# A change to a kernel

A Trainium2 kernel in raw Bass. Each change is traced through the code before it is run; then its result is given, and at the end why.

## The inputs

From the reference program:

~~~python
D_MODEL = 1024
BATCH = 1
SEQ = 1024
DEPTH = 1
RET_HEADS = 4
RET_DK = 64
RET_DV = 128
RET_QK = RET_HEADS * RET_DK
RET_V = RET_HEADS * RET_DV
CHUNK = 128
FOX_HEADS = 8
FOX_DH = 64
FOX_W = FOX_HEADS * FOX_DH
Q_BLOCK = 128
D_FF = -(-8 * D_MODEL // (3 * 256)) * 256
ROPE_BASE = 10000.0
EPS = 1e-6
IN_SIZES = (RET_QK, RET_QK, RET_V, RET_V, FOX_W, FOX_W, FOX_W, FOX_HEADS, D_MODEL, D_MODEL)
IN_COLS = sum(IN_SIZES)
ROPE_THETA = 10000.0
RMS_EPS = 1e-6
NEG_INF = -1e30
MLA_HEADS = 8
MLA_Q_RANK = 256
MLA_KV_RANK = 128
MLA_NOPE_DIM = 64
MLA_ROPE_DIM = 32
MLA_V_DIM = 64
MLA_QK_DIM = MLA_NOPE_DIM + MLA_ROPE_DIM
MLA_WIDTH = MLA_HEADS * MLA_V_DIM
DIL_CONFIGS = ((128, 1), (512, 4), (2048, 16))
DIL_GROUPS = len(DIL_CONFIGS)
DIL_HEADS_PER_GROUP = 8
DIL_HEAD_DIM = 64
DIL_HEADS = DIL_GROUPS * DIL_HEADS_PER_GROUP
DIL_QKV_WIDTH = DIL_HEADS * DIL_HEAD_DIM
DIL_WIDTH = DIL_HEADS_PER_GROUP * DIL_HEAD_DIM
IN_WIDTH = sum(IN_SPLITS)
def setup_inputs(seed=0):
    out = dict(first_inputs(seed))
    for name, value in second_inputs(seed + 1).items():
        if name != "x":
            out[name + "_2"] = value
    return out
def setup_inputs(seed=0):
    import zlib
    import numpy as np
    out = dict(_drawn_inputs(seed))
    spreads = {}
    factors = {'g_mix': 3.223,
     'g_ret_norm': 8.0,
     'g_fox_q': 8.0,
     'g_fox_k': 8.0,
     'g_ffn': 4.223,
     'attn_norm_g_2': 8.0,
     'b_gate_2': 22.437,
     'mla_q_norm_g_2': 8.0,
     'mla_kv_norm_g_2': 8.0,
     'final_norm_g_2': 2.669}
    for name, (base, spread) in spreads.items():
        noise = np.random.default_rng([zlib.crc32(name.encode()), seed]).standard_normal(out[name].shape)
        drawn = base * np.exp(spread * noise) if base else spread * noise
        out[name] = __import__('jax').numpy.asarray(drawn.astype(out[name].dtype))
    for name, factor in factors.items():
        out[name] = (out[name] * factor).astype(out[name].dtype)
    return out
~~~

## The kernel

This version passes the check below. Parts that the changes do not touch are left out, as marked.

~~~python
from contextlib import ExitStack
import numpy as np
import concourse.bass as bass
from concourse import mybir
F32 = mybir.dt.float32
F32R = mybir.dt.float32r
I32 = mybir.dt.int32
ACT = mybir.ActivationFunctionType
ALU = mybir.AluOpType
AX = mybir.AxisListType.X
P = 128
S = 1024
D = 1024
NT = S // P
KT = D // P
HALF = 512
D_FF = 2816
FT = D_FF // P
EPS = 1e-6
NEG = -1e30
RH = 4
MLA_SCALE = 96 ** -0.5
# ... lines 23 to 33 left out
def constants():
    c = np.zeros((P, N_CONST), np.float32)
    def put(name, a):
        at, n = CONST[name]
# ... lines 38 to 51 left out
    scale = np.empty((P, 2 * RH))
# ... lines 53 to 67 left out
def weight_units(w):
    units = []
    def unit(*blocks):
        a = np.concatenate(blocks, 1)
        units.append(np.pad(a, ((0, 0), (0, HALF - a.shape[1]))))
    def rows(a, k, c, n):
        return a[P * k:P * k + P, c:c + n]
    w1, w2 = w["w_in"][0], w["w_in_2"][0]
# ... lines 76 to 97 left out
    for c in range(FT):
        blocks = [rows(w[n][0], k, P * c, P) for n in ("w_gate", "w_up") for k in range(KT)]
        for b in range(0, 16, 4):
            unit(*blocks[b:b + 4])
    plain(w["w_down"][0], FT)
# ... lines 103 to 113 stand in the diff
    for h in range(8):
        blocks = [np.concatenate([rows(w2, k, C2[n] + 512 * g + 64 * h, 64) for n in ("q", "k")], 1)
                  for g in range(3) for k in range(KT)]
        blocks += [rows(w2, k, (C2["z_mla"] if h < 4 else C2["z_dil"]) + P * (h % 4), P) for k in range(KT)]
# ... lines 118 to 124 left out
class Line:
    def __init__(self, sem, steps, loops=False):
        self.sem, self.steps, self.per, self.loops, self.n = sem, steps, len(steps), loops, 0
        self.pos = {s: k + 1 for k, s in enumerate(steps)}
        assert len(self.pos) == self.per, "a step's name is not unique"
    def start(self, eng):
        if self.loops:
            eng.sem_inc(self.sem, self.per)
    def at(self, step, i=0):
        return i * self.per + (self.pos[step] + self.per if self.loops else self.pos[step])
    def did(self, ins, step):
        assert self.steps[self.n % self.per] == step, (step, self.steps[self.n % self.per])
        self.n += 1
        ins.then_inc(self.sem, 1)
    def wait(self, eng, step, i=0):
        eng.wait_ge(self.sem, self.at(step, i))
    def wait_before(self, eng, step, i=0):
        eng.wait_ge(self.sem, self.at(step, i) - self.per)
def flat(*parts):
    out = []
    for x in parts:
        out += [x] if isinstance(x, str) else list(x)
    return out
def build_two_blocks(nc, x, g_mix, b_forget, g_ret, g_fq, g_fk, g_ffn, pos, g_attn, b_gate,
                     g_mq, g_mkv, g_final, consts, stream, out, stop=None, dbg=None):
    root = ExitStack()
    with root:
        def sb(name, shape, dt=F32, scope=root):
            return scope.enter_context(nc.sbuf_tensor(name, shape, dt))
        def sem(name):
            return root.enter_context(nc.semaphore(name))
        def scratch(name, shape):
            return nc.dram_tensor(name, shape, F32, kind="Internal").ap()
# ... lines 158 to 163 left out
        ps = root.enter_context(nc.psum_tensor("ps", [P, 8, HALF], F32))
        raw = sb("raw", [P, 2, HALF])
        wh = sb("wh", [P, 2, HALF], F32R)
        wl = sb("wl", [P, 2, HALF], F32R)
# ... lines 168 to 171 left out
        identr = sb("identr", [P, P], F32R)
# ... lines 173 to 177 left out
        w_hi, w_split, begun = sem("w_hi"), sem("w_split"), sem("units_begun")
# ... lines 179 to 186 left out
        def use_unit(pe, u):
            pe.wait_ge(w_split, u + 3)
        def gemm_tokens(pe, units, n, u0, bank_free, line, steps, xh=hth, xl=htl, ready=None):
            last = units[-1][-1]
            for j, blocks in enumerate(units):
                use_unit(pe, u0 + j)
                for k, c in blocks:
# ... lines 194 to 196 left out
                    for t in range(NT):
                        if first:
                            bank_free(t)
                        for q, (a, b) in enumerate(((xh, wh), (xh, wl), (xl, wh))):
                            ins = nc.tensor.matmul(ps[:, t, 0:n], a[:, k, P * t:P * t + P], b[:, j % 2, c:c + n],
                                                   start=first and q == 0, stop=final and q == 2)
                            if (k, c) == blocks[0] and t == 0 and q == 0:
                                ins.then_inc(begun, 1)
                        if final:
                            line.did(ins, steps[t])
        def gemm_features(pe, blocks, u0, bank_free, line):
            for n, (ah, al, k, bank, first, step) in enumerate(blocks):
# ... lines 209 to 213 left out
                for half in range(2):
                    for q, (w, a) in enumerate(((wh, ah), (wl, ah), (wh, al))):
# ... lines 216 to 218 left out
                        if n % 4 == 0 and half == 0 and q == 0:
                            ins.then_inc(begun, 1)
                if step:
                    line.did(ins, step)
        def feature_step(pe, u, k, bank, line, step, halves=(0, 1)):
# ... lines 224 to 234 left out
        def feature_block(pe, u, bank, line, step, after=None):
# ... lines 236 to 239 left out
        class NormStage:
            def __init__(self, name, scope, gain, final=False, X=None, source=None):
# ... lines 242 to 252 left out
                lo = [[f"lo{t}.{h}" for h in range(2)] if not final else [] for t in range(NT)]
# ... lines 254 to 265 left out
            def act(self, act, tile_ready):
# ... lines 267 to 273 left out
                self.a.did(nc.scalar.activation(self.r[:, 0, :], self.ss[:, 0, :], ACT.Sqrt,
                                                scale=1.0 / D, bias=EPS), "sqrt")
# ... lines 276 to 325 left out
        class Retention:
            def __init__(self, scope):
# ... lines 328 to 367 left out
            def act(self, act):
# ... lines 369 to 399 left out
                a.did(nc.scalar.activation(self.stat[:, 1, :], self.stat[:, 0, :], ACT.Sqrt,
                                           scale=1.0 / 128, bias=EPS), "sqrt")
# ... lines 402 to 416 left out
            def dve(self, dve):
# ... lines 418 to 421 left out
                x1, x2 = z[:, :, :, 0, :], z[:, :, :, 1, :]
                T = [self.T[:, k, :].rearrange("p (t h n) -> p t h n", t=NT, h=8) for k in range(4)]
# ... lines 424 to 440 left out
                for c in range(NT):
# ... lines 442 to 445 left out
                    v.wait(dve, f"mask{c}")
                    v.did(nc.vector.tensor_tensor(self.sl[:], self.sf[:], self.sh[:], ALU.subtract), f"sl{c}")
                    if c < NT - 1:
# ... lines 449 to 456 left out
                        v.wait(dve, f"add{c}")
# ... lines 458 to 480 left out
            def pe(self, pe, u0):
# ... lines 482 to 484 left out
                gemm_tokens(pe, k8, HALF, u0 + 8, lambda t: a.wait(pe, f"z{t}"), p, [f"gv{t}" for t in range(NT)])
# ... lines 486 to 490 left out
                st = dict(h=self.sth, l=self.stl)
# ... lines 492 to 498 left out
                for c in range(NT):
# ... lines 500 to 505 left out
                    if c < NT - 1:
                        operands(c + 1)
                        if c:
                            v.wait(pe, f"add{c - 1}")
# ... lines 510 to 535 left out
        class KeyTile:
            def __init__(self, kt, at, mask=None):
                self.kt, self.at, self.mask = kt, at, mask
        class Unit:
# ... lines 540 to 546 stand in the diff
                N = self.N = self.HEADS * len(units)
                self.units = [units[n % 2] for n in range(N)]
                self.tiles = [(n, j) for n, u in enumerate(self.units) for j in range(len(u.tiles))]
                G = self.n_tiles = len(self.tiles)
                self.first = [self.tiles.index((n, 0)) for n in range(N)]
                self.last = [self.first[n] + len(u.tiles) - 1 for n, u in enumerate(self.units)]
                self.slots = range(start, G + 4)
# ... lines 554 to 563 stand in the diff
                        line += names
                    self.max_uses += self.max_guests(s)
                    for n, t in self.maxima_at(s):
                        steps_p.append(f"mx{n}.{t}")
# ... lines 568 to 580 left out
                self.a, self.v, self.p = (Line(sem(f"{name}_{e}"), x) for e, x in (("act", steps_a), ("dve", steps_v), ("pe", steps_p)))
                self.stored = sem(name + "_stored")
            def at(self, d, s):
                return [h for h in range(self.HEADS) if self.per * h + d == s]
# ... lines 585 to 593 left out
                return [n for n in range(self.N) if s == self.last[n]]
            def alloc(self, scope):
                n = self.name
                self.Vh = sb(n + "_vh", [P, NT, self.HEADS, 65], F32R, scope)
# ... lines 598 to 610 stand in the diff
                    self.max_first(pe)
                else:
                    line, _, step = self.max_uses[k - 1]
                    (self.a if line == "a" else self.v).wait(pe, step)
            def saved(self, eng):
                eng.wait_ge(self.stored, 64)
            def act(self, act):
# ... lines 618 to 630 stand in the diff
                        u = self.units[n]
                        p.wait(act, f"r{n}")
                        a.did(nc.scalar.activation(self.row(n // 2, slice(u.q0, u.q0 + HALF)), ps[0:1, self.MAX, :], ACT.Copy), f"row{n}")
                    for n in self.ended(s - 1):
                        p.wait(act, f"pv{self.last[n]}")
# ... lines 636 to 640 left out
                            v.wait(act, f"on{n}")
                            act.dma_start(heads_dram[self.branch][n // 4], self.OT[:]).then_inc(self.stored, 16)
            def dve(self, dve):
# ... lines 644 to 654 stand in the diff
                        p.wait(dve, "mx%d.%d" % due[-1])
                    for n, t in due:
                        keys, _ = self.units[n].maxima[t]
# ... lines 658 to 663 left out
                    for n in self.ended(s - 3):
# ... lines 665 to 668 left out
                        v.did(nc.vector.tensor_tensor(self.OT[64 * hh:64 * hh + 64, u.q0:u.q0 + HALF], self.OS[0:64, n % 2, :],
                                                      ps[0:64, self.OUT + n % 2, :], ALU.mult), f"on{n}")
            def pe(self, pe, u0):
# ... lines 672 to 683 stand in the diff
                        pairs = self.score_pairs(n // 2, slice(P * kt.kt, P * kt.kt + P), slice(u.q0 + kt.at, u.q0 + HALF))
# ... lines 685 to 691 stand in the diff
                        u, kt, h = self.units[n], self.units[n].tiles[j], n // 2
                        if j == 0:
                            if n >= 2:
                                v.wait(pe, f"on{n - 2}")
                            else:
# ... lines 697 to 703 stand in the diff
                        p.did(nc.tensor.matmul(ps[0:65, o, kt.at:HALF], self.Vh[:, kt.kt, h, :], lo, start=False, stop=final), f"pv{s}")
                    self.pe_prep(pe, s, u0)
                    for m, (n, t) in enumerate(self.maxima_at(s)):
                        u = self.units[n]
                        keys, mask = u.maxima[t]
# ... lines 709 to 735 left out
        class Fox(Streamed):
            MX_AT, ROW_AT, NEWTON = ((-7, -6, -5, -4), (-1, -1, -1, 0)), (-2, 4), 3
            V_BANKS = (0, 1, 6, 7)
            STEPS = (2, 0, 1, 2, 2, 2, 2, 1, 1, 1, 2)
            def __init__(self, scope):
                ts = range(NT)
                self.causal_t = sb("fox_causal_t", [P, P], F32R, scope)
                units = [self.unit(qb) for qb in (1, 0)]
                self.V_ORDER = (2, 3, 0, 1, 4, 5, 6, 7)
                def prep(s):
# ... lines 746 to 770 left out
                self.loaded, self.causal_set, self.fixed = sem("fox_loaded"), sem("fox_causal_set"), sem("fox_fixed")
            def unit(self, qb):
                tiles = [KeyTile(k, max(0, P * (k - 4 * qb)), self.causal_t[:] if k >= 4 * qb else None) for k in range(4 * qb + 4)]
                return Unit(0, HALF * qb, HALF, tiles, [(P * (4 * qb + t + 1), causal_r[:]) for t in range(4)])
# ... lines 775 to 781 left out
            def projected(self):
                return ps[:, self.PROJ:self.PROJ + 2, :].rearrange("p a b -> p (a b)")
            def v_pair(self, T, b):
                return T[:, 2 * b:2 * b + 2, 4:8, 0:64]
            def v_bank(self, b):
                return ps[:, self.V_BANKS[b], :].rearrange("p (t h d) -> p t h d", t=2, h=4)
# ... lines 788 to 795 left out
            def act_first(self, act):
                a, v, p = self.a, self.v, self.p
                act.dma_start(self.bf[:], b_forget[0].partition_broadcast(P)).then_inc(self.loaded, 16)
                for half, g in ((0, g_fq), (1, g_fk)):
                    act.dma_start(self.gcol[64 * half:64 * half + 64, :], g.rearrange("a p -> p a"), allow_slow_non_contiguous=True).then_inc(self.loaded, 16)
# ... lines 801 to 804 left out
                act.wait_ge(self.fixed, 8)
# ... lines 806 to 814 left out
            def act_prep(self, act, s):
                a, v, p = self.a, self.v, self.p
                copy = lambda out, x: nc.scalar.activation(out, x, ACT.Copy)
# ... lines 818 to 937 left out
            def project(self, pe, s, u0):
                a, v, p = self.a, self.v, self.p
                for h in range(self.HEADS):
                    o = s - (-9 if h == 1 else self.per * h - 24)
                    steps = (2,) * 8 if h == 1 else self.STEPS
                    if 0 <= o < len(steps):
                        for n in range(sum(steps[:o]), sum(steps[:o + 1])):
                            if n == 0:
                                if h:
                                    a.wait(pe, f"x.{h - 1}")
                                else:
                                    v.wait(pe, "vl3")
                            feature_step(pe, u0 + (12 + 2 * h if h else 8), n // 2, self.PROJ, p, f"g.{h}", (n % 2,))
# ... lines 951 to 1001 left out
            def __init__(self, name, scope, branches, bias):
                self.bias = bias
                self.br = branches
                self.OTh = sb(name + "_oth", [P, 8, S], F32R, scope)
                self.OTl = sb(name + "_otl", [P, 8, S], F32R, scope)
                self.M = sb(name + "_m", [P, KT, S], F32, scope)
                self.sg = sb(name + "_sg", [P, S], F32, scope)
                self.mm = sb(name + "_mm", [P, S], F32, scope)
                self.bg = sb(name + "_bg", [P, 16], F32, scope)
                self.a = Line(sem(name + "_act"), ["g0", "g1"], loops=True)
                self.v = Line(sem(name + "_dve"), ["m0", "m1", "sum"], loops=True)
                self.p = Line(sem(name + "_pe"), ["a0", "a1", "y0", "y1"], loops=True)
                self.ch, self.cl = sem(name + "_mh"), sem(name + "_ml")
                self.loaded = sem(name + "_loaded")
# ... lines 1016 to 1067 left out
            def __init__(self, scope, merge):
                self.m = merge
                self.R = sb("heads_raw", [P, 8, S], F32, scope)
                self.inn = [sem(f"heads_in{k}") for k in range(8)]
                self.hi, self.lo = sem("heads_hi"), sem("heads_lo")
# ... lines 1073 to 1086 left out
            def __init__(self, scope, merge):
                self.m = merge
                self.R = sb("gate_r", [P, 4, S], F32, scope)
                self.Z = sb("gate_z", [P, 4, S], F32, scope)
                self.inn = [sem(f"gate_in{q}") for q in range(4)]
                self.gated, self.hi, self.lo = sem("gate_gated"), sem("gate_hi"), sem("gate_lo")
# ... lines 1093 to 1114 left out
        class OutProjection:
            def __init__(self, name, norm, merge, source):
                self.norm, self.merge, self.source = norm, merge, source
                self.loaded, self.stored = sem(name + "_loaded"), sem(name + "_stored")
                self.v = Line(sem(name + "_dve"), [f"x{c}.{t}" for c in range(2) for t in range(NT)])
                self.p = Line(sem(name + "_pe"), [f"g{c}.{t}" for c in range(2) for t in range(NT)])
# ... lines 1121 to 1138 left out
        class FeedForward:
            def __init__(self, scope, norm):
                self.norm = norm
                self.FF = sb("ff", [P, FT, S], F32, scope)
                with ExitStack() as over:
                    self.g = sb("ff_gate", [P, 2, HALF * 2], F32, over)
                self.a = Line(sem("up_act"), ["s0", "s1"], loops=True)
                self.v = Line(sem("up_dve"), ["m0", "m1"], loops=True)
                self.p = Line(sem("up_pe"), ["g0", "u0", "g1", "u1"], loops=True)
# ... lines 1148 to 1173 left out
        class Down:
            def __init__(self, scope, ff, x_dram):
                self.ff, self.x_dram = ff, x_dram
                self.fh, self.fl = hth, htl
                self.X = sb("down_x", [P, NT, D], F32, scope)
                self.hi, self.lo, self.kdone = sem("down_hi"), sem("down_lo"), sem("down_kdone")
                self.full, self.added = sem("down_full"), sem("down_added")
                self.loaded, self.stored = sem("down_loaded"), sem("down_stored")
# ... lines 1182 to 1209 left out
            def pe(self, pe, u0):
                def step(i, s, c, first=False, final=False):
# ... lines 1212 to 1239 left out
        def rope(dve, line, i, prefix, x1, x2, cos, sin, t1, t2, loops=True):
# ... lines 1241 to 1251 left out
        class Latent:
            def __init__(self, scope, scope_ct):
# ... lines 1254 to 1265 left out
                self.a = Line(sem("lat_act"), flat("cos", "sin", [f"z{t}" for t in ts], "sq", "sqrt0", "sqrt1", ["th" + x for x in tr]))
                self.v = Line(sem("lat_dve"), flat(
                    "pf", "ang", "r0", "r1", "r2", "r3", "r4", "r5", "r6", "c0", "c1", "c2", "c3",
                    "s0", "s1", "rec", "n0", "n1", "g", "kcopy", rope_steps("k"), ["tl" + x for x in tr]))
                self.p = Line(sem("lat_pe"), flat([f"g{t}" for t in ts], ["tq" + x for x in tr]))
            def act(self, act):
                a, v, p = self.a, self.v, self.p
                act.dma_start(self.pi[:], pos.rearrange("a (t p) -> p (a t)", p=P), allow_slow_non_contiguous=True).then_inc(self.loaded, 16)
                act.dma_start(self.G[:, 0:256], g_mq[0].partition_broadcast(P)).then_inc(self.loaded, 16)
                act.dma_start(self.G[:, 256:384], g_mkv[0].partition_broadcast(P)).then_inc(self.loaded, 16)
# ... lines 1276 to 1290 left out
            def dve(self, dve):
                a, v, p = self.a, self.v, self.p
                ts, tt = nc.vector.tensor_scalar, nc.vector.tensor_tensor
                W = self.w
                dve.wait_ge(self.loaded, 48)
                def chain(ins, step):
                    v.did(ins, step)
                    v.wait(dve, step)
# ... lines 1299 to 1336 left out
            def pe(self, pe, u0):
# ... lines 1338 to 1340 left out
                v.wait(pe, "g")
                for w in range(3):
                    for h in range(2):
                        for t in range(4):
# ... lines 1345 to 1366 stand in the diff
            def score_pairs(self, h, keys, cols):
                b = h % 2
                return ((self.Kh[0:97, b, keys], self.Qh[0:97, b, cols]), (self.Kl[0:96, b, keys], self.Qh[0:96, b, cols]),
# ... lines 1370 to 1379 stand in the diff
                return ps[:, self.v_bank(j, b), :].rearrange("p (t h d) -> p t h d", t=2, h=4)
# ... lines 1381 to 1413 stand in the diff
                    ts(st1[:, :, 64 + 16 * q:80 + 16 * q], rope2[:, 0, :, 32:48], 1.0, None, ALU.mult).then_inc(self.staged, 1)
                for q, f in enumerate((-1.0, 1.0)):
# ... lines 1416 to 1509 stand in the diff
        class Dilated:
            HEADS, SLOTS, RING, LEAD = 8, 10, (2, 3, 0), 2
            PAIRS0 = ((0, 7), (1, 2), (3, 4), (5, 6))
            def __init__(self, scope):
# ... lines 1514 to 1549 left out
                self.a = Line(sem("dil_act"), flat(
# ... lines 1551 to 1554 left out
                self.v = Line(sem("dil_dve"), flat(
# ... lines 1556 to 1558 left out
                self.p = Line(sem("dil_pe"), flat(
# ... lines 1560 to 1565 left out
                self.masks_in, self.masks, self.fixed = sem("dil_masks_in"), sem("dil_masks"), sem("dil_fixed")
# ... lines 1567 to 1594 left out
            def pieces(self, g, tile, at):
                if g == 0:
                    q0, q1 = max(P * tile - 64, 0), min(P * tile + 192, S)
# ... lines 1598 to 1632 left out
            def projected(self, g):
                return ps[:, self.bank(g):self.bank(g) + 2, :].rearrange("p a b -> p (a b)")
# ... lines 1635 to 1755 left out
            def dve(self, dve):
# ... lines 1757 to 1780 left out
                def second(s, g):
# ... lines 1782 to 1784 left out
                    X = self.rotated(s, g)
# ... lines 1786 to 1789 left out
                def low(s, g):
                    a.wait(dve, f"qh{s}.{g}")
                    v.wait(dve, f"add{s}.{g}")
                    R = self.rotated(s, g)
                    v.did(tt(self.G[64:128, g, :], R[0:64, :], self.G[0:64, g, :], ALU.subtract), f"ql{s}.{g}")
                    a.wait(dve, f"kh{s}.{g}")
                    v.did(tt(self.F[0:64, g, :], R[64:128, :], self.F[64:128, g, :], ALU.subtract), f"kl{s}.{g}")
# ... lines 1797 to 1857 left out
            def pe(self, pe, u0):
# ... lines 1859 to 1863 left out
                for b in range(4):
                    T = (self.OS if b < 2 else self.OT)[:].rearrange("p (t n) -> p t n", t=NT)
# ... lines 1866 to 2030 left out
        at = 0
# ... lines 2032 to 2167 left out
def kernel(**inputs):
# ... lines 2169 to 2177 left out
    for name, a in given.items():
        arrays[f"in_{name}_dram"] = a
        args.append(nc.dram_tensor(f"in_{name}_dram", a.shape, _mybir.dt.from_np(a.dtype), kind="ExternalInput").ap())
# ... lines 2181 to 2184 left out
~~~

## The check

Each version is built for the chip and then run in the instruction-level simulator with its race detector on. The run must end, and the outputs must be finite and agree with the reference within bounds. A version can fail by a data race, a semaphore race, a deadlock, NaN or inf, wrong values, a read of memory that it has not written, or a refusal by the build. The simulator fills memory that was never written with NaN and refuses most reads of bytes that still belong to an earlier tile. The race detector takes semaphore waits and drains, with what follows from them, as order. Queue order serves between TensorE's matmuls and transposes, except in the row-tile case below; on another engine it does not order a compute instruction's write after an earlier compute instruction's read, whatever the distance. It also counts as data races, when nothing orders them, two engines on one PSUM bank and 32-partition quadrant, reads included; two matmuls from different row tiles of one tiling mode into one bank and quadrant; and two Pool instructions in which different Q7 cores both read or both write the same 16 partitions, the cores being counted from each operand's start partition. A wait on an engine's compute instruction covers its earlier compute instructions. Most reads of SBUF or PSUM bytes last written under another tensor's name are refused, padding included.

## Change 1, to the kernel above

~~~diff
--- before.py
+++ after.py
@@ -103,11 +103,11 @@
     for k in range(KT):
         unit(rows(w2, k, C2["lat"], LAT))
     uq, ukv = w["w_uq_2"][0], w["w_ukv_2"][0]
-    for j in range(2):
-        unit(*[rows(ukv, 0, 128 * h + 64, 64) for h in range(4 * j, 4 * j + 4)])
     for h in range(8):
         c = 96 * h
         unit(*[np.concatenate([rows(uq, k, c, 96), rows(uq, k, c + 80, 16), rows(uq, k, c + 64, 16)], 1) for k in range(2)], rows(ukv, 0, 128 * h, 64))
+        for j in range(2 if h == 0 else 0):
+            unit(*[rows(ukv, 0, 128 * i + 64, 64) for i in range(4 * j, 4 * j + 4)])
     for pair in range(4):
         for k in range(KT):
             unit(*[rows(w2, k, C2["v"] + 512 * g + P * pair, P) for g in range(3)])
@@ -540,7 +540,7 @@
             def __init__(self, hh, q0, width, tiles, maxima):
                 self.hh, self.q0, self.width, self.tiles, self.maxima = hh, q0, width, tiles, maxima
         class Streamed:
-            HEADS, PROJ, MAX, OUT = 8, 2, 4, 6
+            HEADS, PROJ, MAX, OUT, LEAD, RING = 8, 2, 4, 6, 1, 2
             def __init__(self, name, branch, units, start, scale, first, prep):
                 self.name, self.branch, self.of_head, self.scale = name, branch, units, scale
                 self.per = sum(len(u.tiles) for u in units)
@@ -554,10 +554,11 @@
                 steps_a, steps_v, steps_p = (list(x) for x in first)
                 self.max_uses = []
                 for s in self.slots:
-                    if 0 <= s + 1 < G:
-                        steps_p.append(f"st{s + 1}")
-                        steps_a += [f"hi{s + 1}", f"p{s + 1}"]
-                        steps_v.append(f"lo{s + 1}")
+                    g = s + self.LEAD
+                    if 0 <= g < G:
+                        steps_p.append(f"st{g}")
+                        steps_a += [f"hi{g}", f"p{g}"]
+                        steps_v.append(f"lo{g}")
                     if 0 <= s < G:
                         steps_p.append(f"pv{s}")
                     for line, names in zip((steps_a, steps_v, steps_p), prep(s)):
@@ -598,13 +599,13 @@
                 self.Vl = sb(n + "_vl", [P, NT, self.HEADS, 64], F32R, scope)
                 self.nm = sb(n + "_nm", [P, self.N, 4], F32R, scope)
                 self.rinv = sb(n + "_rinv", [P, 2, 4], F32, scope)
-                self.PTh = sb(n + "_pth", [P, 2, HALF], F32R, scope)
-                self.PTl = sb(n + "_ptl", [P, 2, HALF], F32R, scope)
+                self.PTh = sb(n + "_pth", [P, self.RING, HALF], F32R, scope)
+                self.PTl = sb(n + "_ptl", [P, self.RING, HALF], F32R, scope)
                 self.OS = sb(n + "_os", [P, 2, HALF], F32, scope)
                 self.OT = sb(n + "_ot", [P, S], F32, scope)
             def scores(self, g):
                 n, j = self.tiles[g]
-                return ps[:, g % 2, self.units[n].tiles[j].at:HALF]
+                return ps[:, g % self.RING, self.units[n].tiles[j].at:HALF]
             def max_free(self, pe, what):
                 k = [use[1] for use in self.max_uses].index(what)
                 if not k:
@@ -618,13 +619,13 @@
                 a, v, p, G = self.a, self.v, self.p, self.n_tiles
                 self.act_first(act)
                 for s in self.slots:
-                    g = s + 1
+                    g = s + self.LEAD
                     if 0 <= g < G:
                         at = self.units[self.tiles[g][0]].tiles[self.tiles[g][1]].at
                         p.wait(act, f"st{g}")
-                        if g >= 2:
-                            p.wait(act, f"pv{g - 2}")
-                        a.did(nc.scalar.activation(self.PTh[:, g % 2, at:HALF], self.scores(g), ACT.Exp, scale=self.scale), f"hi{g}")
+                        if g >= self.RING:
+                            p.wait(act, f"pv{g - self.RING}")
+                        a.did(nc.scalar.activation(self.PTh[:, g % self.RING, at:HALF], self.scores(g), ACT.Exp, scale=self.scale), f"hi{g}")
                         a.did(nc.scalar.activation(self.scores(g), self.scores(g), ACT.Exp, scale=self.scale), f"p{g}")
                     self.act_prep(act, s)
                     for n in self.rows_at(s):
@@ -644,11 +645,11 @@
                 a, v, p, G = self.a, self.v, self.p, self.n_tiles
                 self.dve_first(dve)
                 for s in self.slots:
-                    g = s + 1
+                    g = s + self.LEAD
                     if 0 <= g < G:
                         at = self.units[self.tiles[g][0]].tiles[self.tiles[g][1]].at
                         a.wait(dve, f"p{g}")
-                        v.did(nc.vector.tensor_tensor(self.PTl[:, g % 2, at:HALF], self.scores(g), self.PTh[:, g % 2, at:HALF], ALU.subtract), f"lo{g}")
+                        v.did(nc.vector.tensor_tensor(self.PTl[:, g % self.RING, at:HALF], self.scores(g), self.PTh[:, g % self.RING, at:HALF], ALU.subtract), f"lo{g}")
                     self.dve_prep(dve, s)
                     due = self.maxima_at(s)
                     if due:
@@ -672,12 +673,12 @@
                 a, v, p, G = self.a, self.v, self.p, self.n_tiles
                 self.pe_first(pe, u0)
                 for s in self.slots:
-                    g = s + 1
+                    g = s + self.LEAD
                     if 0 <= g < G:
                         n, j = self.tiles[g]
                         u, kt = self.units[n], self.units[n].tiles[j]
-                        if g >= 2:
-                            v.wait(pe, f"lo{g - 2}")
+                        if g >= self.RING:
+                            v.wait(pe, f"lo{g - self.RING}")
                         if j == 0:
                             a.wait(pe, f"row{n}")
                             self.scores_first(pe, n)
@@ -685,7 +686,7 @@
                         for q, (m, r) in enumerate(pairs):
                             ins = nc.tensor.matmul(self.scores(g), m, r, start=q == 0, stop=q == len(pairs) - 1)
                         if kt.mask is not None:
-                            ins = nc.tensor.matmul(ps[:, g % 2, kt.at:kt.at + P], identr[:], kt.mask, start=False, stop=True, skip_group_check=True)
+                            ins = nc.tensor.matmul(ps[:, g % self.RING, kt.at:kt.at + P], identr[:], kt.mask, start=False, stop=True, skip_group_check=True)
                         p.did(ins, f"st{g}")
                     if 0 <= s < G:
                         n, j = self.tiles[s]
@@ -697,7 +698,7 @@
                                 self.out_first(pe, n)
                         v.wait(pe, f"lo{s}")
                         final = j == len(u.tiles) - 1
-                        hi, lo = self.PTh[:, s % 2, kt.at:HALF], self.PTl[:, s % 2, kt.at:HALF]
+                        hi, lo = self.PTh[:, s % self.RING, kt.at:HALF], self.PTl[:, s % self.RING, kt.at:HALF]
                         o = self.OUT + n % 2
                         nc.tensor.matmul(ps[0:65, o, kt.at:HALF], self.Vh[:, kt.kt, h, :], hi, start=j == 0, stop=False)
                         nc.tensor.matmul(ps[0:64, o, kt.at:HALF], self.Vl[:, kt.kt, h, :], hi, start=False, stop=False)
@@ -1345,22 +1346,23 @@
                             ins = nc.tensor.transpose(ps[:, 2 * w + h, P * t:P * t + P], self.J[:, 4 * h + t, P * w:P * w + P], ident[:])
                         p.did(ins, f"tq{w}.{h}")
         class Latents(Streamed):
-            MX_AT, ROW_AT = ((-7, -6, -5, -4), (0, 1, 2, 3)), (-2, 5)
+            LEAD, RING, PROJ = 2, 3, 3
+            MX_AT, ROW_AT = ((-7, -6, -5, -4), (1, 2, 3, 4)), (-3, 5)
             def __init__(self, scope, lat):
                 self.lat = lat
                 units = [Unit(0, HALF * qb, HALF, [KeyTile(k, 0) for k in range(NT)], [(S, None)] * 4) for qb in range(2)]
                 def prep(s):
-                    at = lambda step, d: [f"{step}.{h}" for h in self.at(d, s)]
-                    return (flat(at("qn", -12), at("qp", -10), at("kh", -8)),
-                            flat(at("t1", -12), at("t2", -12), at("x", -11), at("ql0", -11), at("ql1", -10), at("kl", -8)),
-                            flat(at("q", -13), at("k", -9)))
-                w = [f"{j}.{b}" for j in range(2) for b in range(4)]
-                super().__init__("mla", 2, units, -16, MLA_SCALE,
-                                 (flat(["w" + x for x in w], "tb", "kp0", "kp1"), flat(["wl" + x for x in w], "kq0", "kq1"), ["v0", "v1", "tt", "tk"]), prep)
+                    at = lambda d, *steps: [f"{step}.{h}" for h in self.at(d, s) for step in steps]
+                    four = lambda slot, step: [f"{step}.{b}" for b in range(4)] if s == slot else []
+                    return (flat(four(-18, "w0"), at(-17, "qn0", "qp0"), at(-11, "qn1"), at(-9, "qp1", "kh0"), at(-8, "kh1"), four(-6, "w1")),
+                            flat(at(-19, "ta0", "tb0"), four(-18, "wl0"), at(-18, "x0"), at(-17, "ql0"), at(-16, "qm0"),
+                                 at(-11, "ta1", "tb1"), at(-10, "x1", "ql1"), at(-9, "qm1", "kl0"), at(-8, "kl1"), four(-6, "wl1")),
+                            flat(at(-20, "q0"), ["tt", "tk"] if s == -20 else [], ["v0"] if s == -19 else [], at(-16, "q1"), at(-9, "k0"), at(-8, "k1"), ["v1"] if s == -7 else []))
+                super().__init__("mla", 2, units, -20, MLA_SCALE, (["tb", "kp0", "kp1"], ["kq0", "kq1"], []), prep)
                 self.alloc(scope)
                 f = lambda name: sb("mla_" + name, [P, 2, S], F32R, scope)
                 self.Qh, self.Ql, self.Kh, self.Kl = f("qh"), f("ql"), f("kh"), f("kl")
-                self.TB, self.T = sb("mla_tb", [P, S], F32, scope), sb("mla_t", [P, S], F32, scope)
+                self.TB, self.T = sb("mla_tb", [P, S], F32, scope), sb("mla_t", [P, HALF], F32, scope)
                 self.fixed, self.staged = sem("mla_fixed"), sem("mla_staged")
             def row(self, h, cols):
                 return self.Qh[96:97, h % 2, cols]
@@ -1370,10 +1372,8 @@
                         (self.Kh[0:96, b, keys], self.Ql[0:96, b, cols]))
             def max_pair(self, h, q, k):
                 return self.Qh[0:96, h % 2, q], self.Kh[0:96, h % 2, k]
-            def projected(self, a, b):
-                return ps[a:b, self.PROJ:self.PROJ + 2, :].rearrange("p a b -> p (a b)")
             def v_bank(self, j, b):
-                return (4, 5, 6, 7)[b] if j == 0 else (2, 3, 0, 1)[b]
+                return (0, 1, 2, 6 + j)[b]
             def v_pair(self, T, j, b):
                 return T[:, 2 * b:2 * b + 2, 4 * j:4 * j + 4, 0:64]
             def v_made(self, j, b):
@@ -1381,33 +1381,44 @@
             def act_first(self, act):
                 a, v, p = self.a, self.v, self.p
                 act.wait_ge(self.fixed, 2)
-                for j in range(2):
-                    p.wait(act, f"v{j}")
-                    for b in range(4):
-                        a.did(nc.scalar.activation(self.v_pair(self.Vh, j, b), self.v_made(j, b), ACT.Copy), f"w{j}.{b}")
                 p.wait(act, "tk")
                 a.did(nc.scalar.activation(self.TB[64:128, :], ps[64:128, 4:6, :].rearrange("p a b -> p (a b)"), ACT.Copy), "tb")
                 for b in range(2):
                     a.did(nc.scalar.activation(self.Kh[64:96, b, :], ps[64:96, 6:8, :].rearrange("p a b -> p (a b)"), ACT.Copy), f"kp{b}")
             def act_prep(self, act, s):
                 a, v, p = self.a, self.v, self.p
-                for h in self.at(-12, s):
-                    p.wait(act, f"q.{h}")
+                copy = lambda out, x: nc.scalar.activation(out, x, ACT.Copy)
+                cols = (slice(0, HALF), slice(HALF, S))
+                if s == -18:
+                    p.wait(act, "v0")
+                    for b in range(4):
+                        a.did(copy(self.v_pair(self.Vh, 0, b), self.v_made(0, b)), f"w0.{b}")
+                for h in self.at(-17, s):
+                    p.wait(act, f"q0.{h}")
                     if h >= 2:
                         p.wait(act, f"st{self.per * h - 17}")
-                    a.did(nc.scalar.activation(self.Qh[0:64, h % 2, :], self.projected(0, 64), ACT.Copy), f"qn.{h}")
-                for h in self.at(-10, s):
-                    v.wait(act, f"x.{h}")
-                    a.did(nc.scalar.activation(self.Qh[64:96, h % 2, :], self.T[64:96, :], ACT.Copy), f"qp.{h}")
+                    a.did(copy(self.Qh[0:64, h % 2, cols[0]], ps[0:64, self.PROJ, :]), f"qn0.{h}")
+                    v.wait(act, f"x0.{h}")
+                    a.did(copy(self.Qh[64:96, h % 2, cols[0]], self.T[64:96, :]), f"qp0.{h}")
+                for h in self.at(-11, s):
+                    p.wait(act, f"q1.{h}")
+                    a.did(copy(self.Qh[0:64, h % 2, cols[1]], ps[0:64, self.PROJ, :]), f"qn1.{h}")
+                for h in self.at(-9, s):
+                    v.wait(act, f"x1.{h}")
+                    a.did(copy(self.Qh[64:96, h % 2, cols[1]], self.T[64:96, :]), f"qp1.{h}")
+                    p.wait(act, f"k0.{h}")
+                    a.did(copy(self.Kh[0:64, h % 2, cols[0]], ps[0:64, self.PROJ, :]), f"kh0.{h}")
                 for h in self.at(-8, s):
-                    p.wait(act, f"k.{h}")
-                    a.did(nc.scalar.activation(self.Kh[0:64, h % 2, :], self.projected(0, 64), ACT.Copy), f"kh.{h}")
+                    p.wait(act, f"k1.{h}")
+                    a.did(copy(self.Kh[0:64, h % 2, cols[1]], ps[0:64, self.PROJ, :]), f"kh1.{h}")
+                if s == -6:
+                    p.wait(act, "v1")
+                    for b in range(4):
+                        a.did(copy(self.v_pair(self.Vh, 1, b), self.v_made(1, b)), f"w1.{b}")
             def dve_first(self, dve):
                 a, v, p = self.a, self.v, self.p
                 tt, ts = nc.vector.tensor_tensor, nc.vector.tensor_scalar
                 st1, st2 = self.OS[:].rearrange("p a b -> p (a b)").rearrange("p (t n) -> p t n", t=NT), self.OT[:].rearrange("p (t n) -> p t n", t=NT)
-                nc.vector.memset(self.Kh[96:97, :, :].bitcast(F32), 1.0).then_inc(self.fixed, 1)
-                nc.vector.memset(self.Vh[:, :, :, 64].bitcast(F32), 1.0).then_inc(self.fixed, 1)
                 nc.vector.memset(st1[:, :, 0:64], 0.0).then_inc(self.staged, 1)
                 nc.vector.memset(st2, 0.0).then_inc(self.staged, 1)
                 for q in range(2):
@@ -1416,94 +1427,128 @@
                     ts(st1[:, :, 96 + 16 * q:112 + 16 * q], rope2[:, 1, :, 32:48], f, None, ALU.mult).then_inc(self.staged, 1)
                 dve.wait_ge(self.staged, 6)
                 nc.vector.tensor_copy(st2[:, :, 64:96], kpe[:]).then_inc(self.staged, 1)
-                for j in range(2):
-                    for b in range(4):
-                        a.wait(dve, f"w{j}.{b}")
-                        v.did(tt(self.v_pair(self.Vl, j, b), self.v_made(j, b), self.v_pair(self.Vh, j, b), ALU.subtract), f"wl{j}.{b}")
+                nc.vector.memset(self.Kh[96:97, :, :].bitcast(F32), 1.0).then_inc(self.fixed, 1)
+                nc.vector.memset(self.Vh[:, :, :, 64].bitcast(F32), 1.0).then_inc(self.fixed, 1)
                 a.wait(dve, "kp1")
                 for b in range(2):
                     v.did(tt(self.Kl[64:96, b, :], ps[64:96, 6:8, :].rearrange("p a b -> p (a b)"), self.Kh[64:96, b, :], ALU.subtract), f"kq{b}")
             def dve_prep(self, dve, s):
                 a, v, p = self.a, self.v, self.p
                 tt = nc.vector.tensor_tensor
-                for h in self.at(-12, s):
-                    b = h % 2
-                    p.wait(dve, f"q.{h}")
-                    if h >= 2:
-                        p.wait(dve, f"st{self.per * h - 17}")
-                    v.did(tt(self.projected(64, 96), self.projected(64, 96), self.TB[64:96, :], ALU.mult), f"t1.{h}")
-                    v.did(tt(self.T[64:96, :], self.projected(96, 128), self.TB[96:128, :], ALU.mult), f"t2.{h}")
+                cols = (slice(0, HALF), slice(HALF, S))
+                nope, pe_, rot, T = ps[0:64, self.PROJ, :], ps[64:96, self.PROJ, :], ps[96:128, self.PROJ, :], self.T[64:96, :]
+                def products(h, n):
+                    p.wait(dve, f"q{n}.{h}")
+                    if n == 0:
+                        a.wait(dve, "tb")
+                    v.did(tt(pe_, pe_, self.TB[64:96, cols[n]], ALU.mult), f"ta{n}.{h}")
+                    v.did(tt(T, rot, self.TB[96:128, cols[n]], ALU.mult), f"tb{n}.{h}")
+                def total(h, n):
+                    v.wait(dve, f"tb{n}.{h}")
+                    v.did(tt(T, pe_, T, ALU.add), f"x{n}.{h}")
+                def low(h, n):
+                    a.wait(dve, f"qn{n}.{h}")
+                    v.did(tt(self.Ql[0:64, h % 2, cols[n]], nope, self.Qh[0:64, h % 2, cols[n]], ALU.subtract), f"ql{n}.{h}")
+                def low_rotated(h, n):
+                    a.wait(dve, f"qp{n}.{h}")
+                    v.did(tt(self.Ql[64:96, h % 2, cols[n]], T, self.Qh[64:96, h % 2, cols[n]], ALU.subtract), f"qm{n}.{h}")
+                def low_keys(h, n):
+                    a.wait(dve, f"kh{n}.{h}")
+                    v.did(tt(self.Kl[0:64, h % 2, cols[n]], nope, self.Kh[0:64, h % 2, cols[n]], ALU.subtract), f"kl{n}.{h}")
+                def values(j):
+                    for b in range(4):
+                        a.wait(dve, f"w{j}.{b}")
+                        v.did(tt(self.v_pair(self.Vl, j, b), self.v_made(j, b), self.v_pair(self.Vh, j, b), ALU.subtract), f"wl{j}.{b}")
+                for h in self.at(-19, s):
+                    products(h, 0)
+                if s == -18:
+                    values(0)
+                for h in self.at(-18, s):
+                    total(h, 0)
+                for h in self.at(-17, s):
+                    low(h, 0)
+                for h in self.at(-16, s):
+                    low_rotated(h, 0)
                 for h in self.at(-11, s):
-                    b = h % 2
-                    v.wait(dve, f"t2.{h}")
-                    v.did(tt(self.T[64:96, :], self.projected(64, 96), self.T[64:96, :], ALU.add), f"x.{h}")
-                    a.wait(dve, f"qn.{h}")
-                    v.did(tt(self.Ql[0:64, b, :], self.projected(0, 64), self.Qh[0:64, b, :], ALU.subtract), f"ql0.{h}")
+                    products(h, 1)
                 for h in self.at(-10, s):
-                    b = h % 2
-                    a.wait(dve, f"qp.{h}")
-                    v.did(tt(self.Ql[64:96, b, :], self.T[64:96, :], self.Qh[64:96, b, :], ALU.subtract), f"ql1.{h}")
+                    total(h, 1)
+                    low(h, 1)
+                for h in self.at(-9, s):
+                    low_rotated(h, 1)
+                    low_keys(h, 0)
                 for h in self.at(-8, s):
-                    a.wait(dve, f"kh.{h}")
-                    v.did(tt(self.Kl[0:64, h % 2, :], self.projected(0, 64), self.Kh[0:64, h % 2, :], ALU.subtract), f"kl.{h}")
+                    low_keys(h, 1)
+                if s == -6:
+                    values(1)
             def pe_first(self, pe, u0):
-                a, v, p = self.a, self.v, self.p
+                pass
+            def unit_of(self, h):
+                return h + 2 if h else 0
+            def project(self, u, begins, c, width, ks, half):
                 C = dict(h=self.lat.CTh, l=self.lat.CTl)
                 W = dict(h=wh, l=wl)
-                for j in range(2):
-                    use_unit(pe, u0 + j)
-                    for t in range(NT):
-                        for q, (m, r) in enumerate((("h", "h"), ("h", "l"), ("l", "h"))):
-                            ins = nc.tensor.matmul(ps[:, self.v_bank(j, t // 2), 256 * (t % 2):256 * (t % 2) + 256], C[m][:, 2, P * t:P * t + P], W[r][:, j, 0:256],
-                                                   start=q == 0 and t % 2 == 0, stop=q == 2, skip_group_check=True)
-                            if t == 0 and q == 0:
-                                ins.then_inc(begun, 1)
-                    p.did(ins, f"v{j}")
+                for k in ks:
+                    for q, (m, r) in enumerate((("h", "h"), ("l", "h"), ("h", "l"))):
+                        ins = nc.tensor.matmul(ps[0:width, self.PROJ, :], W[m][:, u % 2, c + P * (k % 2):c + P * (k % 2) + width],
+                                               C[r][:, k, HALF * half:HALF * half + HALF], start=k == ks[0] and q == 0, stop=k == ks[-1] and q == 2)
+                        if begins and k == ks[0] and q == 0:
+                            ins.then_inc(begun, 1)
+                return ins
+            def tables(self, pe):
                 pe.wait_ge(self.staged, 7)
-                v.wait(pe, "wl0.3")
                 for T, bank, step in ((self.OS[:].rearrange("p a b -> p (a b)"), 4, "tt"), (self.OT[:], 6, "tk")):
                     for t in range(NT):
                         ins = nc.tensor.transpose(ps[:, bank + t // 4, P * (t % 4):P * (t % 4) + P], T[:, P * t:P * t + P], ident[:])
-                    p.did(ins, step)
-                pe.wait_ge(self.fixed, 2)
-            def project(self, u, c, width, halves):
+                    self.p.did(ins, step)
+            def values(self, pe, u0, j):
                 C = dict(h=self.lat.CTh, l=self.lat.CTl)
                 W = dict(h=wh, l=wl)
-                for k, half in halves:
-                    for q, (m, r) in enumerate((("h", "h"), ("l", "h"), ("h", "l"))):
-                        ins = nc.tensor.matmul(ps[0:width, self.PROJ + half, :], W[m][:, u % 2, c + P * (k % 2):c + P * (k % 2) + width],
-                                               C[r][:, k, HALF * half:HALF * half + HALF], start=k != 1 and q == 0, stop=k != 0 and q == 2)
-                        if k == 0 and half == 0 and q == 0:
+                use_unit(pe, u0 + 1 + j)
+                for t in range(NT):
+                    if t == 6 and j == 0:
+                        self.v.wait(pe, "kq1")
+                    elif t == 0 and j == 1:
+                        self.v.wait(pe, "wl0.3")
+                    for q, (m, r) in enumerate((("h", "h"), ("h", "l"), ("l", "h"))):
+                        ins = nc.tensor.matmul(ps[:, self.v_bank(j, t // 2), 256 * (t % 2):256 * (t % 2) + 256], C[m][:, 2, P * t:P * t + P], W[r][:, (1 + j) % 2, 0:256],
+                                               start=q == 0 and t % 2 == 0, stop=q == 2, skip_group_check=True)
+                        if t == 0 and q == 0:
                             ins.then_inc(begun, 1)
-                return ins
+                self.p.did(ins, f"v{j}")
             def pe_prep(self, pe, s, u0):
                 a, v, p = self.a, self.v, self.p
-                for n, d in enumerate((-16, -15, -14, -13)):
-                    for h in self.at(d, s):
-                        if n == 0:
-                            v.wait(pe, f"kl.{h - 1}" if h else "wl1.1")
-                            use_unit(pe, u0 + 2 + h)
-                        ins = self.project(h, 0, P, ((n // 2, n % 2),))
-                        if n == 3:
-                            p.did(ins, f"q.{h}")
-                for n, d in enumerate((-10, -9)):
-                    for h in self.at(d, s):
-                        if n == 0:
-                            v.wait(pe, f"ql0.{h}")
-                        ins = self.project(h, 2 * P, 64, ((2, n),))
-                        if n == 1:
-                            p.did(ins, f"k.{h}")
+                for h in self.at(-20, s):
+                    if h:
+                        v.wait(pe, f"kl1.{h - 1}")
+                    use_unit(pe, u0 + self.unit_of(h))
+                    p.did(self.project(self.unit_of(h), True, 0, P, (0, 1), 0), f"q0.{h}")
+                if s == -20:
+                    self.tables(pe)
+                if s == -19:
+                    self.values(pe, u0, 0)
+                for h in self.at(-16, s):
+                    v.wait(pe, f"ql0.{h}")
+                    p.did(self.project(self.unit_of(h), False, 0, P, (0, 1), 1), f"q1.{h}")
+                for h in self.at(-9, s):
+                    v.wait(pe, f"ql1.{h}")
+                    p.did(self.project(self.unit_of(h), False, 2 * P, 64, (2,), 0), f"k0.{h}")
+                for h in self.at(-8, s):
+                    v.wait(pe, f"kl0.{h}")
+                    p.did(self.project(self.unit_of(h), False, 2 * P, 64, (2,), 1), f"k1.{h}")
+                if s == -7:
+                    self.values(pe, u0, 1)
             def max_first(self, pe):
                 self.a.wait(pe, "tb")
             def max_operands(self, pe, h):
-                self.a.wait(pe, f"kh.{h}")
+                self.a.wait(pe, f"kh1.{h}")
             def scores_first(self, pe, n):
                 if n == 0:
                     self.v.wait(pe, "wl1.3")
                 if n % 2 == 0:
-                    self.v.wait(pe, f"kl.{n // 2}")
+                    self.v.wait(pe, f"kl1.{n // 2}")
             def out_first(self, pe, n):
-                self.v.wait(pe, "kq1")
+                self.v.wait(pe, "wl1.3")
         class Slot:
             def __init__(self, g, tiles, c0, c1, mask):
                 self.g, self.tiles, self.c0, self.c1, self.mask = g, tiles, c0, c1, mask
~~~

### Trace

1. Hunks in order.
   - `weight_units`: head 0's unit comes first, then the two value units, then heads 1 to 7.
   - `Streamed`: `LEAD, RING` replace the constants 1 and 2 in step names, PTh, PTl and the score banks.
   - `Latents` constants: LEAD 2, RING 3, PROJ 3 (one bank), new MX_AT and ROW_AT, start -20. T becomes [P, HALF]. Step names are split by half.
   - `v_bank` becomes (0, 1, 2, 6+j).
   - ACT: w0, qn, qp, kh and w1 move into `act_prep`.
   - DVE: the `fixed` memsets move after the staging; products, totals and lows run per half.
   - PE: `pe_first` is empty. `tables`, `values` and `project` run from `pe_prep`, with new waits and a new `begun` placement.

2. Unit numbering. For h=0 the builder emits unit 0 (head 0), then unit 1 (values 0) and unit 2 (values 1). Head 1 is unit 3 and head 7 is unit 9. `unit_of(h)` gives 0, 3, 4, ..., 9. `values` uses `use_unit(pe, u0 + 1 + j)` and slots `(1 + j) % 2`, which are 1 and 0. The total stays ten and the contents match the indices.

3. Ring of scores. G is 8 heads × 16 tiles = 128. At slot s the score tile is g=s+2.
   - First trips: s=-2 writes bank 0, s=-1 bank 1, s=0 bank 2. At s=1, g=3 goes to bank 0 after `lo0`.
   - PTh slot 0 is rewritten by `hi3` after `pv0`. PE issues st3 at s=1, after pv0 at s=0.
   - Middle trip: g=64 uses bank 1 and waits `lo61` and `pv61`. PE reached pv61 at s=61, before st64 at s=62.
   - Last: g=127 uses bank 1 at s=125 and waits `lo124`.
   - DVE's PTl write for g follows `p{g}`, and ACT had waited `pv{g-3}` before it. The ring is ordered.

4. Banks at the start. `tables` writes 4, 5 (tt) and 6, 7 (tk); `q0.0` writes bank 3. Values 0 writes 0, 1, 2, 6, and before t=6 waits `kq1`. The kq reads of 6 and 7 follow `kp1`, so bank 6 has been read by both engines. Values 1 writes 0, 1, 2, 7 after `wl0.3`, which is later on DVE than kq1. Scores begin after `wl1.3`, as does OUT. How the earlier phase hands over banks 0 to 5 is in lines left out.

5. Removed `pe.wait_ge(self.fixed, 2)`. PE reads of Kh row 96 follow `row{n}` on ACT, and ACT began with `act.wait_ge(self.fixed, 2)`. That chain still orders them. The `staged` count is 2 + 2 + 2, then 1 for the kpe copy, making 7; the table wait is met.

6. Could the start lock up? PE: q0.0, staged, tt, tk. ACT: fixed, tk, tb, kp0, kp1. DVE: kq0, kq1, then ta0.0 after q0.0 and tb. PE values 0 gets kq1, then v0; ACT gives w0; DVE gives wl0, then x0.0; ACT gives qn0.0 and qp0.0. DVE gives ql0.0, then PE issues q1.0. No cycle appears in the printed waits.

7. Weight slots over time: does head 0's weight survive until its last read? `wh` and `wl` are `[P, 2, HALF]`, so unit 2 goes over unit 0. Trips for head 0, with `begun` relative to u0:
   - s=-20: `project(0, True, ..., 0)` reads slot 0; `begun` becomes 1.
   - s=-19: `values(pe, u0, 0)` reads slot 1, and its first matmul does `ins.then_inc(begun, 1)`; `begun` becomes 2.
   - s=-16: `q1.0` reads slot 0 with `u % 2` = 0.
   - s=-9 and s=-8: `k0.0` and `k1.0` read slot 0, columns 256 to 319.
   - s=-7: values 1 waits for unit 2's split and reads slot 0; `begun` becomes 3.

8. When may unit 2 be written? The writer's lines are left out, but the printed protocol bounds a wait on `begun`. Unit 2's own increment comes only after `use_unit` of unit 2, so its writer cannot require 3 without hanging every stream. It can require at most 2, reached at s=-19. In the old order that was sound, since unit 1 began only after the last matmul of unit 0, and each head's last k matmul preceded the next head's first. Now q1.0, k0.0 and k1.0 come after the permission. No increment printed here follows k1.0 and reaches the writer before it may write. So unit 2's write of `wh[:, 0]` and `wl[:, 0]` is unordered with the slot 0 reads of q1.0, k0.0 and k1.0. In practice those matmuls could also take value weights, giving wrong queries and keys for head 0.

9. Heads 1 to 7: unit 3 starts at slot -4 after k1.0 and values 1, and its k reads at slots 7 and 8 precede unit 4 at slot 12. Only head 0 has the overlap.

10. T halved: who orders its reuse between halves? `qm0.0` at s=-16 reads `T` on DVE. `tb1.0` at s=-11 overwrites the same 512 columns on DVE. Its waits: `p.wait(dve, "q1.0")`; PE issued q1.0 after `v.wait(pe, "ql0.0")`, and ql0.0 precedes qm0.0 in the vector line. No score wait exists yet, since the first g comes at s=-2, and no maximum is due before s=-7. Between them stands only ta1.0. Nothing waits on qm0.0, and queue order on DVE does not order a write after an earlier read for this check. The write of T is unordered with the read in qm0.0, visible entirely in printed lines. ACT's read in `qp0.0` is safe, since qm0.0 waited for it, and DVE carries that forward.

11. The other uses of PROJ: k0.0 overwrites bank 3 after ql1.0, which follows qn1.0 and x1.0; k1.0 follows kl0.0; the next q0 follows kl1. The second `ta` product reads and writes `pe_` in place, and `total` waits `tb`, which covers it. Operands are legal: each PSUM operand is one input beside SBUF, or two identical PSUM inputs do not occur (`ta` has bank 3 and TB). Space changes by +2 KiB for each of PTh and PTl and -2 KiB for T; the total cannot be formed from printed lines.

12. Weighing. Two unordered pairs were found. The T pair rests wholly on printed waits and holds on any schedule. The weight slot pair rests on what `begun` can express, and also implies wrong head 0 values, but the detector would flag the access first. No deadlock or refused operand turned up. The forecast is a data race, on T in `tb1.0` against `qm0.0` or on `wh`/`wl` slot 0 against unit 2.

Verdict before the run: it fails with a data race (chance of passing: 4 in 100).

### Result

The version failed with a data race.

~~~text
RaceCondition: Single-core race (core 0)
READ(wh) without proper synchronization with prior op WRITE(wh) which is Pool instruction #652, but this READ is only synchronized with Pool instructions through #650.
Prior Instruction I-97 :  PL TensorTensor wait:S[units_begun]>=R[Pool_tmp_94] out=[dt.float32r@wh_set:[[1024, 128], [1, 512]]] in=[dt.float32@raw_set:[[1024, 128], [1, 512]], dt.float32@zeros_set:[[1, 128], [0, 512]]] op=AluOpType.add  update:S[w_hi]++1
Current Instruction I-11117 :  PE Matmult wait:S[mla_dve]>=10 out=[dt.float32@ps_set+1536:[[4096, 128], [1, 512]]] in=[dt.float32r@lat_cth_set+512:[[3072, 128], [1, 512]], dt.float32r@wh_set:[[1024, 128], [1, 128]]] start_tensor_calc=True stop_tensor_calc=False tile_size=(128, 128) tile_position=(0, 0) 
~~~

## Trying a fix

Steps 7 and 8 found this fault. The reader is `q1.0`: `mla_dve>=10` is `ql0.0`. It is synchronized through Pool #650, but Pool #652 overwrites `wh` once `units_begun` permits. That permission must follow `k1.0`. Step 10's unordered T pair needs a `qm0` wait too.

~~~diff
--- before.py
+++ after.py
@@ -1442,4 +1442,6 @@
                     if n == 0:
                         a.wait(dve, "tb")
+                    else:
+                        v.wait(dve, f"qm0.{h}")
                     v.did(tt(pe_, pe_, self.TB[64:96, cols[n]], ALU.mult), f"ta{n}.{h}")
                     v.did(tt(T, rot, self.TB[96:128, cols[n]], ALU.mult), f"tb{n}.{h}")
@@ -1514,5 +1516,5 @@
                         ins = nc.tensor.matmul(ps[:, self.v_bank(j, t // 2), 256 * (t % 2):256 * (t % 2) + 256], C[m][:, 2, P * t:P * t + P], W[r][:, (1 + j) % 2, 0:256],
                                                start=q == 0 and t % 2 == 0, stop=q == 2, skip_group_check=True)
-                        if t == 0 and q == 0:
+                        if j == 1 and t == 0 and q == 0:
                             ins.then_inc(begun, 1)
                 self.p.did(ins, f"v{j}")
@@ -1537,4 +1539,7 @@
                     v.wait(pe, f"kl0.{h}")
                     p.did(self.project(self.unit_of(h), False, 2 * P, 64, (2,), 1), f"k1.{h}")
+                    if h == 0:
+                        p.wait(pe, "k1.0")
+                        pe.sem_inc(begun, 1)
                 if s == -7:
                     self.values(pe, u0, 1)
~~~

The second count of `begun` now comes after a wait for `k1.0`, so unit 2 is written only after head 0's last weight read. Values 1 adds the third count, and the total stays ten. `tb1` now follows `qm0`, an earlier step of the same line, so that wait cannot lock. The risks are a left-out writer needing the second count before `k1.0`, and a further fault in later slots. Both look small. Chance of passing: 80 in 100.

The patched version passed the check.

The run confirms that the three hunks, which make two repairs, together clear the check; neither repair was tested alone, and the patched version was not run on a chip. It cures the fault, since unit 2's permission now follows `k1.0`. That the refused write fills unit 2, and how its writer counts, rest on left-out lines. The patch gives up refilling slot 0 during head 0's projections and holds PE for `k1.0`. The change otherwise stays.

## Why change 1 failed

The deciding rule is the check's: only semaphore waits and drains, with what follows from them, order a read on one engine against a write on another. Before the change each unit's reads all preceded the next unit's first matmul, so that matmul could release the slot. By the Trainium skill's page on PSUM, a sequencer instruction does not mark earlier engine work complete, so the wait before `sem_inc` matters. A chip could be harmed too: the skill's architecture page calls unsynced access to the same memory a real hazard (not run).

The trace in hindsight. The forecast was right, and step 8 decided it; the message and the passing run bear it out. Step 1 is false in one detail that does not affect the forecast: only w0 and w1 move into `act_prep`, while qn, qp and kh were there before the change and are only split by half and, all but `kh1`, moved to other slots. Step 8 inferred the writer's gate from the protocol, its lines being left out; the named wait on `units_begun` supports it. Step 12 left open which pair is reported; the result settles it as `wh`. Step 10's second fault, qm0.0 reading `T` before tb1.0 overwrites it, follows from the printed waits, but no message names it. The patched version does not have it, since `products` waits for `qm0` when n is 1. The failing code with that pair alone was not run.

To carry over. When a change interleaves units that share a two-slot weight buffer, check that the increment which releases a slot still comes after the last read of the unit in it, not merely at the first use of the next unit.
